# Conditioned decoder layer with windowed attention, forget-gate attention and gated MLP

A Trainium2 kernel in Tile, and a series of changes to it. Each change is traced through the code, then its result is given.

The 2048 tokens are handled as four blocks of 512. For each block `prep_tile` normalises the rows, `s1(n)` modulates and projects them, attention units (`swa`, `fox`) write `y_d[n]`, and `s3(n)` does the output projection, the gated residual, the second norm, the MLP and the final store. Each fp32 operand of the dense matmuls is split into an F32R high part and a remainder, and three matmuls per pair accumulate in PSUM. PSUM is shared by three tags, `"d"` with four slots, `"s"` with three and `"o"` with one, while SBUF tiles rotate through tags such as `"t"`, `"hh"`, `"hl"`, `"act"` and `"w"`. Tile derives the semaphores from the traced reads and writes; the PE stream is held in code order by `manual_schedule`, and DVE and SP are held so inside `first_groups`.

## The inputs

The reference program's inputs, by name, type and shape:

~~~text
x: float32 [1, 2048, 1024]
c: float32 [1, 1024]
w_ada: float32 [1024, 6144]
b_ada: float32 [6144]
g_attn: float32 [1024]
w_in: float32 [1024, 2312]
b_f: float32 [8]
sinks: float32 [8]
w_out: float32 [1024, 1024]
g_mlp: float32 [1024]
w_up: float32 [1024, 5632]
conv_w: float32 [3, 5632]
conv_b: float32 [5632]
w_down: float32 [2816, 1024]
g_final: float32 [1024]
~~~

## The kernel

This version passes the check below. Parts that the changes do not touch are left out, as marked.

~~~python
from contextlib import ExitStack, nullcontext
import concourse.bass as bass
import concourse.tile as tile
from concourse import mybir
from concourse.masks import make_identity
from concourse._compat import with_exitstack
F32 = mybir.dt.float32
F32R = mybir.dt.float32r
BF16 = mybir.dt.bfloat16
AF = mybir.ActivationFunctionType
ALU = mybir.AluOpType
AX = mybir.AxisListType
P = 128
D = 1024
S = 2048
TB = 512
NB = S // TB
KT = D // P
HD = 64
NH = 8
DFF = 2816
NF = DFF // P
EPS = 1e-6
BIG = 1e30
NT = 10
RM = [1.0, 1.1, 1.0, 1.2]
GAPS = [1.5, 1.5, 1.2, 1.5]
FG = 3
NW = 1 + (FG > 0)
FL = 3
FK = 4
WS = 10
KEEP = (0, 1)
DEPTH = 2
PB = 3
SD = 1
AD = 0
HOOKS = (13, 17, 20)
KB = 6
VB = 5
CB = 0
CN = 3
CS0 = 1
CS1 = 2
EH = 6
MY = 1
QB = 3
MXB = 2
MMB = 1
WIDE = 2
LOOK = 2
ACB = 2
TAS = [1.5, 3, 4, 2]
TBS = [1.2, 1.6, 1.2, 1.6]
OTAILS = [3, 3, 2, 3]
TC_ = 3.0
LATS = [0, 2, 2, 2]
SGAPS = [1.3, 0.4, 1.6, 0.7]
ALTS = [1, 4, 1, 4, 2, 2]
B1S = [6, 7.5, 9, 3]
B2S = [0, 3, 3, 1]
AHEADS = [3, 2, 2, 2]
MRG = 1.0
OUT_ORDER = [4, 5, 6, 7, 0, 1, 2, 3]
@with_exitstack
def tile_decoder_layer(
    ctx: ExitStack,
    tc: tile.TileContext,
    x: bass.AP,
    c: bass.AP,
    w_ada: bass.AP,
    b_ada: bass.AP,
    g_attn: bass.AP,
    w_in_c: bass.AP,
    w_in_v0: bass.AP,
    w_in_v1: bass.AP,
    w_in_h0: bass.AP,
    w_in_h1: bass.AP,
    b_f: bass.AP,
    sinks: bass.AP,
    w_out: bass.AP,
    g_mlp: bass.AP,
    w_up: bass.AP,
    conv_w: bass.AP,
    conv_b: bass.AP,
    w_down: bass.AP,
    g_final: bass.AP,
    out: bass.AP,
):
    nc = tc.nc
    xs = x[0]
    ys = out[0]
    cp = ctx.enter_context(tc.tile_pool(name="cp", bufs=1))
    dr = ctx.enter_context(tc.tile_pool(name="dr", bufs=1, space=bass.MemoryType.DRAM))
    wp = ctx.enter_context(tc.tile_pool(name="wp", bufs=2))
    hp = ctx.enter_context(tc.tile_pool(name="hp", bufs=KT))
    ap = ctx.enter_context(tc.tile_pool(name="ap", bufs=NF))
    tp = ctx.enter_context(tc.tile_pool(name="tp", bufs=9))
    sp = ctx.enter_context(tc.tile_pool(name="sp", bufs=8))
    at = ctx.enter_context(tc.tile_pool(name="at", bufs=2))
    pd = ctx.enter_context(tc.tile_pool(name="pd", bufs=4, space=bass.MemoryType.PSUM))
    pa = ctx.enter_context(tc.tile_pool(name="pa", bufs=1, space=bass.MemoryType.PSUM))
    def r32(a):
        return a.bitcast(F32)
    def pscale(o, i, s):
        nc.scalar.activation(o, i, AF.Copy, scale=s)
    def dense_ps(w=512):
        t = pd.tile([P, 512], F32, tag="d", name="d")
        return t[:, :w]
    nc.scalar.preload_act_table_set("exp_and_others")
    ctx.enter_context(tc.manual_schedule(engines={mybir.EngineType.PE}))
    def side_ps(w=512):
        t = pa.tile([P, 512], F32, tag="s", name="sd", bufs=3)
        return t[:, :w]
    ident = cp.tile([P, P], F32, tag="ident", name="ident")
    make_identity(nc, ident)
    ones = cp.tile([P, P], F32, tag="ones", name="ones")
    nc.vector.memset(ones, 1.0)
    tri = cp.tile([P, P], F32, tag="tri", name="tri")
# ... lines 120 to 124 left out
    cmask = cp.tile([P, P], F32, tag="cmask", name="cmask")
# ... lines 126 to 130 left out
    dist = cp.tile([P, 256], F32, tag="dist", name="dist")
# ... lines 132 to 143 left out
    mhalf = cp.tile([P, 4], F32, tag="mhalf", name="mhalf")
    nc.vector.memset(mhalf, -0.5)
    bfr = cp.tile([P, 4, NH], F32, tag="bfr", name="bfr")
    nsink = cp.tile([P, NH], F32, tag="nsink", name="nsink")
    def small_loads():
        nc.sync.dma_start(bfr, b_f[None, None, :].to_broadcast([P, 4, NH]))
        nc.sync.dma_start(nsink, sinks[None, :].to_broadcast([P, NH]))
        nc.vector.tensor_scalar(nsink, nsink, -1.0, None, ALU.mult)
    def columns_load(src, n):
        t = tp.tile([n, P], F32, tag="t", name="colraw")
        nc.sync.dma_start(t, src)
        return t
    def columns(src, n, name, t=None):
        if t is None:
            t = columns_load(src, n)
        ps = side_ps(n)
        nc.tensor.transpose(ps, t, ident[:n, :n])
        o = cp.tile([P, n], F32, tag=name, name=name)
        nc.vector.tensor_copy(o, ps)
        return o
    mod = cp.tile([P, 48], F32, tag="mod", name="mod")
    scl = cp.tile([P, 16], F32, tag="scl", name="scl")
    def ada_chunk(i, accs):
        acc = ap.tile([P, 512], F32, tag="act", name="acc")
        for k in range(KT):
            w = ap.tile([P, 512], F32, tag="act", name="wada")
            with behind():
                nc.sync.dma_start(w, w_ada[i, k])
            ada_step(acc, w, k)
            yield
        accs.append(acc)
    def ada_pair(i, k, acc):
        w = at.tile([P, 2, 256], F32, tag="t", name="wada2", bufs=NT)
        nc.sync.dma_start(w, w_ada[i, k].rearrange("p (s n) -> p s n", s=2))
        ada_step(acc, w.rearrange("p s n -> p (s n)"), k)
    def ada_step(acc, w, k):
        if k == 0:
            nc.vector.tensor_scalar(acc, w, cc[:, 0:1], 1.0, ALU.mult, ALU.mult)
        else:
            nc.vector.scalar_tensor_tensor(
                acc, w, cc[:, k : k + 1], acc, ALU.mult, ALU.add
            )
    def mod_cols(accs, j0):
        n = 4 * len(accs)
        ps = side_ps(n)
        for j in range(n):
            nc.tensor.matmul(
                ps[:, j : j + 1], accs[j // 4][:, (j % 4) * P : (j % 4 + 1) * P],
                ones[:, 0:1], start=True, stop=True,
            )
        nc.vector.tensor_add(mod[:, j0 : j0 + n], ps, bada[:, j0 : j0 + n])
    ga_d = dr.tile([2, D], F32, tag="gad", name="gad")
    def mod_rows(accs, j0, dst):
        for i, a in enumerate(accs):
            ps = side_ps()
            nc.tensor.matmul(ps, ones, a, start=True, stop=True)
            b = tp.tile([P, 512], F32, tag="t", name="badar")
            lo = j0 * P + i * 512
            nc.sync.dma_start(b[0:1, :], b_ada[None, lo : lo + 512])
            nc.vector.tensor_add(b[0:1, :], ps[0:1, :], b[0:1, :])
            if dst == 1:
                nc.vector.tensor_scalar(b[0:1, :], b[0:1, :], 0.5, None, ALU.mult)
            nc.sync.dma_start(ga_d[dst : dst + 1, i * 512 : (i + 1) * 512], b[0:1, :])
    def brow(src, name, pool=ap, tag="act", bufs=NF):
        b = pool.tile([P, 512], F32, tag=tag, name=name, bufs=bufs)
        nc.sync.dma_start(b, src.to_broadcast([P, 512]))
        return b
    late = {}
    def first_groups():
        rows = ready.pop(0)
        xts = []
        for k in range(KT):
            if k % 4 == 2:
                ps = pa.tile([P, 512], F32, tag="o", name="o0")
            else:
                ps = side_ps()
            transposes(ps, rows, k)
            xt = ap.tile([P, TB], F32, tag="act", name="xt")
            nc.scalar.copy(xt, ps)
# ... lines 223 to 225 left out
        for tag, bufs in (("s", 3), ("o", 1), ("s", 3))[:FG]:
            acc.append(pa.tile([P, 512], F32, tag=tag, name="acc0", bufs=bufs))
        def shape(i, a):
            ps = side_ps(4)
            for j in range(4):
# ... lines 231 to 257 left out
        for i in range(5):
            sums = None
            if i < 4:
                sums = ap.tile([P, 512], F32, tag="act", name="acc")
# ... lines 262 to 288 left out
    def prologue_late():
        srcs = [(g_mlp, KT, "gml")]
        srcs += [(conv_w[t], 2 * NF, f"cw{t}") for t in range(3)]
        srcs += [(conv_b, 2 * NF, "cb")]
        raws = []
        for src, n, name in srcs:
            raws.append(columns_load(src.rearrange("(k p) -> k p", p=P), n))
            yield 0.0, 3.0
        yield 0.0, 12.0
        for (src, n, name), t in zip(srcs, raws):
            late[name] = columns(None, n, name, t)
            yield 0.1, 1.0
    def prologue_later():
        for chunks in ((4, 5), range(6, 10), (10, 11)):
# ... lines 303 to 312 left out
            else:
# ... lines 314 to 317 left out
                late["mod"] = True
    def woven(side, extra, every):
        for i, event in enumerate(side):
            yield event
            if i % every == every - 1:
                next(extra, None)
        while "gate" not in late:
            next(extra)
    def scratch(shape, dt, name):
        return [dr.tile(shape, dt, tag=f"{name}{n}", name=f"{name}{n}") for n in range(NB)]
# ... lines 328 to 333 left out
    def split_w(raw, shape):
        wh = wp.tile(shape, F32R, tag="w", name="wh", bufs=WS)
        wl = wp.tile(shape, F32R, tag="w", name="wl", bufs=WS)
        if flow["split"] == len(reqs) - 1 or flow["split"] in calm:
            n = shape[1] // 2
            for a in (slice(0, n), slice(n, 2 * n)):
                nc.scalar.copy(wh[:, a, :], raw[:, a, :])
                nc.vector.tensor_sub(wl[:, a, :], raw[:, a, :], r32(wh[:, a, :]))
        else:
            nc.scalar.copy(wh, raw)
            nc.vector.tensor_sub(wl, raw, r32(wh))
        return wh, wl
    def behind():
        return tc.issue_after(flow["last"]) if "last" in flow else nullcontext()
# ... lines 348 to 350 left out
    kept, mode = {}, {}
    def want(shape, srcs, key=None, use=None):
        if use is not None:
            mode[len(reqs)] = (key, use)
        reqs.append((shape, srcs))
    def load_kept(i, shape, key):
        pair = []
        for a in range(2):
            w = wp.tile(shape, F32R, tag="w", name="wkh" if a == 0 else "wkl", bufs=WS)
            flow["last"] = nc.sync.dma_start(r32(w), kept[key][a]).ins
            pair.append(w)
        parts[i] = tuple(pair)
    def store_kept(pair, shape, key):
        d = dr.tile([2] + list(shape), F32, tag=f"ws{key}", name=f"ws{key}")
        for a in range(2):
            nc.sync.dma_start(d[a], r32(pair[a]))
        kept[key] = d
    def feed(loads, splits):
        while flow["loaded"] < min(loads, len(reqs)):
            i = flow["loaded"]
            shape, srcs = reqs[i]
            key, use = mode.get(i, (None, "raw"))
            if use == "load":
                load_kept(i, shape, key)
            else:
                raws[i] = wp.tile(shape, F32, tag="w", name="wr", bufs=WS)
                for dst, src in srcs:
                    flow["last"] = nc.sync.dma_start(raws[i][dst], src).ins
            flow["loaded"] += 1
        while flow["split"] < min(splits, len(reqs)):
            i = flow["split"]
            key, use = mode.get(i, (None, "raw"))
            if use != "load":
                parts[i] = split_w(raws.pop(i), reqs[i][0])
                if use == "store":
                    store_kept(parts[i], reqs[i][0], key)
            flow["split"] += 1
    def weights():
        i = flow["used"]
        feed(i + (FL if i in raws or i + 2 not in mode or mode[i + 2][1] != "load" else FK), i + 2)
        flow["used"] += 1
        return parts.pop(i)
    def want_s1(n):
        if n == 0:
            for k2 in range(KT // 2):
                for w in (w_in_h0, w_in_h1)[:NW]:
                    want([P, 2, w.shape[3]], [((slice(None),), w[k2])])
        cols = []
        for i in range(4):
            if n > 0:
                cols += [768 + i * P, 1280 + i * P]
            elif i >= FG:
                cols += [1280 + i * P]
        def want_cols(cols):
            for col in cols:
                want([P, KT, P], [((slice(None),), w_in_c[col // P - (col > 640)])])
        want_cols(cols)
        for ch in range(2):
            wd = 320 + 8 * ch
            for k0, nk in ((0, 3), (3, 3), (6, 2)):
                srcs = [((slice(None),), (w_in_v0, w_in_v1)[ch][:, k0 : k0 + nk, :])]
                want([P, nk, wd], srcs)
        want_cols([i * P for i in range(5)])
    def use_of(n, key):
        if key not in first_use:
            first_use[key] = KEEP[len(first_use) % len(KEEP)]
        at0 = first_use[key]
        return "load" if n > at0 else "store" if n == at0 else "raw"
    first_use = {}
    def want_rows(src, order, n, name):
        for half in range(2):
            for k2 in [k // 2 for k in order if k % 2 == 0]:
                key = f"{name}{half}_{k2}"
                want([P, 2, 512], [((slice(None),), src[half, k2])], key, use_of(n, key))
    def want_s3(n):
        want_rows(w_out, OUT_ORDER, n, "o")
        calm.update(range(len(reqs) - CB, len(reqs) + CN))
        for f in range(NF):
            for ci in (f, NF + f):
                key = f"u{ci}"
                want([P, KT, P], [((slice(None),), w_up[ci])], key, use_of(n, key))
        want_rows(w_down, range(NF), n, "d")
    def sumsq(row, out, junk=None):
        if junk is None:
            junk = tp.tile([P, 512], F32, tag="t", name="junk")
        nc.scalar.activation(junk, row, AF.Square, scale=D ** -0.5, accum_out=out)
    def rsqrt(ss):
        rs = sp.tile([P, 1], F32, tag="rs", name="rs")
        nc.gpsimd.tensor_scalar(rs, ss[:, 0:1], ss[:, 1:2], EPS, ALU.add, ALU.add)
        nc.gpsimd.tensor_tensor(rs, rs, mhalf[:, 0:1], ALU.pow)
        return rs
    def sums():
        return sp.tile([P, 2], F32, tag="ss", name="ss", bufs=12)
    def rms(halves):
        ss = sums()
        for i, r in enumerate(halves):
            sumsq(r, ss[:, i : i + 1])
        return rsqrt(ss)
    def load_rows(pool, tag, src, n, t, half, name):
        r = pool.tile([P, 512], F32, tag=tag, name=name)
        nc.sync.dma_start(
            r, src[n * TB + t * P : n * TB + (t + 1) * P, half * 512 : (half + 1) * 512]
        )
        return r
    def transposes(ps, rows, k):
        for t, row in enumerate(rows):
            nc.tensor.transpose(
                ps[:, t * P : (t + 1) * P],
                row[k // 4][:, (k % 4) * P : (k % 4 + 1) * P], ident,
            )
        return ps
    def modulate_one(hh, hl, ps, k, a0, s0):
        raw = tp.tile([P, TB], F32, tag="t", name="hraw")[:, : ps.shape[1]]
        nc.scalar.activation(
            raw, ps, AF.Identity, bias=mod[:, s0 + k : s0 + k + 1],
            scale=scl[:, a0 + k : a0 + k + 1],
        )
        pscale(hh, raw, 1.0)
        nc.vector.tensor_sub(hl, raw, r32(hh))
    def h_pair(hh, hl, k, name="h"):
        if k not in hh:
            hh[k] = hp.tile([P, TB], F32R, tag="hh", name=name + "h")
            hl[k] = hp.tile([P, TB], F32R, tag="hl", name=name + "l")
        return hh[k], hl[k]
    def lazy_h(rows, a0, s0, parts=1):
        hh, hl = {}, {}
        made = [0] * parts
        nt, w = 4 // parts, TB // parts
        def need(k, part=0, side=False):
            c = slice(part * w, (part + 1) * w)
            while made[part] <= min(k, KT - 1):
                j = made[part]
                a, b = h_pair(hh, hl, j)
                ps = side_ps(w) if side else dense_ps(w)
                transposes(ps, rows[part * nt : (part + 1) * nt], j)
                modulate_one(a[:, c], b[:, c], ps, j, a0, s0)
                made[part] += 1
        return hh, hl, need
    deferred = []
    def run_deferred():
        while deferred:
            deferred.pop(0)()
    def prep_tile(n, t):
        with behind():
            row = [load_rows(ap, "act", xs, n, t, i, "xrow") for i in range(2)]
        rs = rms(row)
        for r in row:
            pscale(r, r, rs)
        ready.setdefault(n, []).append(row)
    def prep(n):
        for t in range(4):
            prep_tile(n, t)
    ready, early = {}, {}
    def store_group(ps, dst, r0, scale):
        th = tp.tile([P, TB], F32R, tag="t", name="qh")
        tl = tp.tile([P, TB], F32R, tag="t", name="ql")
        nc.scalar.activation(th, ps, AF.Copy, scale=scale)
        nc.vector.scalar_tensor_tensor(tl, ps, scale, r32(th), ALU.mult, ALU.subtract)
        nc.sync.dma_start(dst[0, r0 : r0 + P, :], r32(th))
        nc.sync.dma_start(dst[1, r0 : r0 + P, :], r32(tl))
    def log1p(e):
        z = sp.tile([P, 4, NH], F32, tag="lz", name="lz", bufs=1)
        z2 = sp.tile([P, 4, NH], F32, tag="lz2", name="lz2", bufs=1)
        nc.vector.tensor_scalar(z, e, 2.0, None, ALU.add)
        nc.vector.reciprocal(z, z)
        nc.vector.tensor_mul(z, z, e)
        nc.vector.tensor_mul(z2, z, z)
        nc.vector.tensor_scalar(e, z2, 1.0 / 17, None, ALU.mult)
        for k in range(15, 1, -2):
            nc.vector.scalar_tensor_tensor(e, e, 1.0 / k, z2, ALU.add, ALU.mult)
        nc.vector.scalar_tensor_tensor(e, e, 1.0, z, ALU.add, ALU.mult)
        nc.vector.tensor_scalar(e, e, 2.0, None, ALU.mult)
    def s1(n):
        if n == 0:
            need = None
            with tc.manual_schedule(engines={mybir.EngineType.DVE, mybir.EngineType.SP}):
                hh, hl = first_groups()
        else:
            hh, hl, need = early.pop(n) if n in early else lazy_h(ready.pop(n), 0, 0)
            need(2)
            yield 1.3
            yield "B", 1.0
        def group(col, dst, r0, scale, ahead=None):
            wh, wl = weights()
            ps = dense_ps()
            for k in range(KT):
                if ahead is not None:
                    ahead(k + 2)
                for i, (a, b) in enumerate(((wh, hh), (wh, hl), (wl, hh))):
                    nc.tensor.matmul(
                        ps, a[:, k, :], b[k],
# ... lines 542 to 553 left out
        lf = sp.tile([P, 4, NH], F32, tag="lf", name="lf", bufs=1)
        for ch in range(2):
# ... lines 556 to 572 left out
            s5 = tp.tile([P, 4, 2, HD], F32R, tag="t", name="vst5")
            for t in range(4):
                st = tp.tile([P, 4, 2, HD], F32R, tag="t", name="vst")
# ... lines 576 to 585 left out
        na = sp.tile([P, 4, NH], F32, tag="na", name="na", bufs=1)
# ... lines 587 to 591 left out
        def sums_of_gates():
# ... lines 593 to 595 left out
            bc = cp.tile([P, 4 * (n + 1), NH], F32, tag=f"bc{n}", name="bc")
            tot = sp.tile([P, NH], F32, tag="tot", name="tot", bufs=2)
# ... lines 598 to 623 left out
    def load_q(n, r0, t0, g, w):
        qt = at.tile([P, 2, g, w], F32R, tag="q", name="q", bufs=QB)
        for u in range(2):
            for i in range(g):
                nc.sync.dma_start(
                    r32(qt[u * HD : (u + 1) * HD, :, i, :]),
                    q_d[n][:, r0 + i * HD : r0 + (i + 1) * HD, t0 : t0 + w].rearrange(
                        "a d t -> d a t"
                    ),
                )
        return qt
    def split(src, e0=0):
        ph = at.tile([P, 512], F32R, tag="ph", name="ph", bufs=PB)
        pl = at.tile([P, 512], F32R, tag="pl", name="pl", bufs=PB)
        nc.scalar.copy(ph[:, e0:], src[:, e0:])
        nc.vector.tensor_sub(pl[:, e0:], src[:, e0:], r32(ph[:, e0:]))
        return ph, pl
    def swa(n):
        units = []
        for jj in range(2):
            st = {}
            def setup(jj=jj, st=st):
                kks, vvs = [], []
                for hf in range(2):
                    kk = at.tile([P, TB], F32R, tag="kk", name="kka", bufs=KB)
                    vv = at.tile([P, 4, P], F32R, tag="vv", name="vva", bufs=VB)
# ... lines 650 to 668 left out
            def slopes(jj=jj, st=st):
                alis = []
                for g2 in range(2):
                    al = at.tile([P, 2, 256], F32, tag="mx", name="ali", bufs=MXB)
                    for g in range(2):
                        pscale(al[:, g, :], dist, -(2.0 ** -(jj * 4 + g2 * 2 + g + 1)))
                    alis.append(al)
                st["alis"] = alis
# ... lines 677 to 679 left out
    def swa_unit(n, jj, j, st, setup, slopes):
# ... lines 681 to 685 left out
        def pair(g2):
            if g2 == 0:
                sm["nm"] = sp.tile([P, 4], F32, tag="nm4", name="nm4")
                sm["ls"] = sp.tile([P, 4], F32, tag="ls4", name="ls4")
# ... lines 690 to 693 left out
            tt2 = at.tile([P, 2, 256], F32, tag="t", name="tsw", bufs=NT)
# ... lines 695 to 697 left out
            ps2 = pa.tile([P, 2, 256], F32, tag="s", name="s", bufs=3)
# ... lines 699 to 721 left out
            es = sp.tile([P, 4], F32, tag="es", name="es")
# ... lines 723 to 729 left out
        def before():
            if j == 0:
                setup()
            st["q", j] = [
                load_q(n, (jj * 4 + g2 * 2) * HD, j * P, 2, P) for g2 in range(2)
            ]
        blks = [1] if first else [0, 1]
        pos = {}
        def group(b):
            pt = pa.tile([P, 512], F32, tag="s", name="pt", bufs=3)
# ... lines 740 to 745 left out
            def pv():
                if b == blks[0]:
                    pos[0] = pa.tile([P, 512], F32, tag="o", name="o")
                po = pos[0]
                v = st["vvs"][j // 2][:, j % 2 + b, :]
                nc.tensor.matmul(po, v, ph, start=(b == blks[0]), stop=False)
                nc.tensor.matmul(po, v, pl, start=False, stop=(b == 1))
                if b == 1:
                    finish(po, y_d[n][jj * 256 : (jj + 1) * 256, lo : lo + P].rearrange(
                        "(g e) t -> e g t", e=HD))
# ... lines 756 to 761 left out
    def finish(po, dst):
        yo = tp.tile([HD, 512], F32, tag="t", name="yo")
        nc.scalar.copy(yo, po[HD:P, :])
        nc.vector.tensor_add(yo, po[0:HD, :], yo)
        nc.sync.dma_start(dst, yo.rearrange("e (g t) -> e g t", g=4))
    turns = {"sub": 0, "acc": 0}
    def adder(every, key):
        turns[key] += 1
        return nc.vector
    def fox(n, h):
        st = {}
        wide = n < WIDE
        def setup():
            st["kks"], st["vvs"] = [], []
            for m in range(n + 1):
                kk = at.tile([P, TB], F32R, tag="kk", name="kkb", bufs=KB)
                vv = at.tile([P, 4, P], F32R, tag="vv", name="vvb", bufs=VB)
# ... lines 779 to 790 left out
        def load_parts(pr):
# ... lines 792 to 797 left out
            for a in range(2):
                qt = at.tile([P, TB], F32R, tag="q", name="q", bufs=QB)
# ... lines 800 to 810 left out
    def fox_unit(n, h, pr, w, st, before):
# ... lines 812 to 824 left out
        def bias(kb):
            return biases[n][:, kb, h : h + 1]
        def low(c0):
            return min(c0, w - 256)
        def keep_max(tt, c0):
            if len(tts) == 2 and not c0:
                sm["mx"] = at.tile([P, 512], F32, tag="mx", name="mx", bufs=MXB)
                nc.vector.tensor_tensor(sm["mx"], tts[0], tt, ALU.max)
            elif len(tts) > 1:
                if len(tts) == 2:
                    sm["mx"] = at.tile([P, 512], F32, tag="mx", name="mx", bufs=MXB)
# ... lines 836 to 846 left out
        def score(g):
            tt = at.tile([P, 512], F32, tag="t", name="t", bufs=NT)
            tts.append(tt)
            ps = pa.tile([P, 512], F32, tag="s", name="s", bufs=3)
# ... lines 851 to 874 left out
        def columns_max():
            ps = pa.tile([P, 4, P], F32, tag="s", name="mt", bufs=3)
            for u in range(nj):
                nc.tensor.transpose(ps[:, u, :], sm["mx"][:, u * P : (u + 1) * P], ident)
            sm["m"] = sp.tile([P, 4], F32, tag="m", name="m")
            nc.vector.tensor_reduce(sm["m"][:, :nj], ps[:, :nj, :], AX.X, ALU.max)
        def over_rows(c):
            ps = pa.tile([P, 512], F32, tag="s", name="mb", bufs=3)
            for u in range(nj):
                nc.tensor.transpose(
                    ps[:, u * P : (u + 1) * P], c[:, u : u + 1].to_broadcast([P, P]), ident
                )
            return ps
        def exps():
            mm = at.tile([P, 512], F32, tag="mm", name="mm", bufs=MMB)
            nc.scalar.copy(mm[:, :w], over_rows(sm["m"])[:, :w])
            for g, parts in enumerate(steps):
# ... lines 892 to 904 left out
                elif g == 1:
                    sm["acc"] = at.tile([P, 512], F32, tag="acc", name="acc", bufs=ACB)
# ... lines 907 to 915 left out
        def sums_of_rows():
            ps = pa.tile([P, 4, P], F32, tag="s", name="lt", bufs=3)
# ... lines 918 to 924 left out
            rl = sm["rl"] = sp.tile([P, 4], F32, tag="rl", name="rl")
# ... lines 926 to 930 left out
        def group(g):
            c = low(steps[g][0][2]) if per == 1 else 0
            ph, pl = split(tts[g], c)
            def pv():
                if g == 0:
                    sm["o"] = pa.tile([P, 512], F32, tag="o", name="o")
# ... lines 937 to 948 left out
                if g == len(steps) - 1:
                    yo = tp.tile([HD, 512], F32, tag="t", name="yo")
# ... lines 951 to 970 left out
    def prime(n):
        units = [u for h in range(NH) for u in fox(n, h)] + swa(n)
        units[0]["before"]()
        units[0]["before"] = None
        primed[n] = units
# ... lines 976 to 988 left out
        def wait_of(j):
            u = units[j]
            if j not in done:
                return 1e9
            return done[j] + (u["turns"][0][1] if u["turns"] else u["lat"]) - clock[0]
# ... lines 994 to 1039 left out
    halo = cp.tile([P, 2 * NF, 2], F32, tag="halo", name="halo")
    def rowmm(order, get, half, ahead, tail=2, hook=None, got=None):
        acc = [dense_ps() for _ in range(4)]
        n_k = len(order)
        got = {} if got is None else got
        keys = [(h, k) for h in range(2) for k in order]
        def mm(t, k, w, parts, i):
            ts = slice(t * P, (t + 1) * P)
            wh, wl = w
            ah, al = parts
            for l, r in ((ah, wh), (ah, wl), (al, wh)):
                nc.tensor.matmul(
                    acc[t], l[:, ts], r[:, k % 2, :],
                    start=(i == 0 and l is ah and r is wh),
                    stop=(i == n_k - 1 and l is al),
                )
# ... lines 1056 to 1086 left out
    def yprep(n, part):
        if part == 0:
            ready["y", n] = ({}, {})
        yh, yl = ready["y", n]
        for k in OUT_ORDER[4 * part : 4 * part + 4]:
            raw = ap.tile([P, TB], F32, tag="act", name="yraw")
            nc.sync.dma_start(raw, y_d[n][k * P : (k + 1) * P, :])
            a, b = h_pair(yh, yl, k, "y")
            pscale(a, raw, 1.0)
            nc.vector.tensor_sub(b, raw, r32(a))
    def s3(n, after=()):
# ... lines 1098 to 1100 left out
        yh, yl = ready.pop(("y", n))
        rows = []
        for t in range(4):
            rows.append([load_rows(ap, "act", xs, n, t, i, "x1row") for i in range(2)])
        sss = []
        extra = late["extra"]
        seen = 0
        for half in range(2):
            cs = slice(half * 512, half * 512 + 512)
            gb = brow(ga_d[0:1, cs], "gb1")
            tail = OTAILS[n] if half == 1 else 2
            for r in rowmm(OUT_ORDER, lambda k: (yh[k], yl[k]), half, AHEADS[n], tail):
                if not isinstance(r, list):
                    yield r
                    next(extra, None)
                    seen += 1
                    if seen == 6:
                        run_deferred()
            for t in range(4):
                tmp = tp.tile([P, 512], F32, tag="t", name="gtmp")
                row = rows[t][half]
                nc.vector.tensor_mul(tmp, r[t], gb)
                adder = nc.vector
                adder.tensor_add(row, row, tmp)
                nc.sync.dma_start(x1_d[n][t * P : (t + 1) * P, cs], row)
                if half == 0:
                    sss.append(sums())
                sumsq(row, sss[t][:, half : half + 1], tmp)
                if half == 1:
                    rs = rsqrt(sss[t])
                    pscale(rows[t][0], rows[t][0], rs)
                    nc.scalar.activation(tmp, row, AF.Copy, scale=rs)
                    rows[t][1] = tmp
        while "mod" not in late:
            next(extra)
        yield "B", B1S[n]
        h2h, h2l, need = lazy_h(rows, 8, 24, 2)
        need(2, 0)
        yield 1.3
# ... lines 1140 to 1144 left out
        def get(k):
            if "h" in tails:
                ah, al = h_pair({}, {}, k, "t")
            else:
                ah = tp.tile([P, TB], F32R, tag="t", name="ah")
                al = tp.tile([P, TB], F32R, tag="t", name="al")
            nc.scalar.copy(ah, acts[k])
            nc.vector.tensor_sub(al, acts[k], r32(ah))
            return ah, al
        for f in range(NF):
# ... lines 1155 to 1159 left out
            def up(ps, w, k, hf, hn):
                c = slice(hf * TB // hn, (hf + 1) * TB // hn)
                for i, (a, b) in enumerate(((0, h2h), (0, h2l), (1, h2h))):
                    nc.tensor.matmul(
                        ps[:, c], w[a][:, k, :], b[k][:, c],
                        start=(k == 0 and i == 0), stop=(k == KT - 1 and i == 2),
                    )
            if f == 0:
                ws = [weights(), weights()]
                ups = [dense_ps(), dense_ps()]
                for hf in range(2):
                    for part in range(2):
                        for k in range(KT):
                            need(k + 2, hf)
                            if hf == 0 and part == 1:
                                need(k // 2, 1)
                            up(ups[part], ws[part], k, hf, 2)
                            if k % 4 == 3:
                                yield 1.3
            for part in range(2):
# ... lines 1180 to 1189 left out
                u = tp.tile([P, TB], F32, tag="u", name="u", bufs=3)
# ... lines 1191 to 1212 left out
            e = tp.tile([P, TB], F32, tag="t", name="e")
            nc.scalar.activation(e, g, AF.Tanh, scale=0.5)
            nc.vector.tensor_mul(a, a, g)
            act = ap.tile([P, TB], F32, tag="act", name="act")
            nc.vector.scalar_tensor_tensor(act, e, 1.0, a, ALU.add, ALU.mult)
            acts.append(act)
        pre = {}
        def mid(part):
            half = pre["half"]
            if half == 0 and part == 0:
# ... lines 1223 to 1252 left out
        for half in range(2):
# ... lines 1254 to 1264 left out
            def gate(t, adder):
                row = pre["rows"][t][1]
                tmp = tp.tile([P, 512], F32, tag="t", name="gtmp2")
                nc.vector.tensor_mul(tmp, r[t], pre["gb"])
                adder.tensor_add(row, row, tmp)
                return pre["rows"][t]
            def store(t, row, i):
                nc.sync.dma_start(
                    ys[n * TB + t * P : n * TB + (t + 1) * P, i * 512 : (i + 1) * 512], row
                )
            def finish_rows(t, rs, pair, i0=0):
                for i in range(i0, 2):
                    nc.vector.scalar_tensor_tensor(
                        pair[i], pair[i], rs, pre["gf"][i], ALU.mult, ALU.mult
                    )
                    store(t, pair[i], i)
            if half == 0:
                for t in range(4):
                    tmp = tp.tile([P, 512], F32, tag="t", name="gtmp2")
# ... lines 1284 to 1303 left out
                def finish_one(t):
                    sumsq(pairs[t][1], sss[t][:, 1:2])
                    finish_rows(t, rsqrt(sss[t]), pairs[t])
# ... lines 1307 to 1309 left out
    def chain(*gens):
        for g in gens:
            yield from g
    def merge(main, side, ratio):
        done_m = done_s = 0.0
        since, need = 1e9, 0.0
        for main_event in main:
# ... lines 1317 to 1330 left out
            ):
                try:
                    cost, need = next(side)
                    done_s += cost
                    spent += cost + (need if bubble else 0.0)
                    clock[0] += cost
                    since = 0.0
                except StopIteration:
                    side = None
        if side is not None:
            for cost, need in side:
                clock[0] += cost
    def att_cost(n):
        return MRG * (44.0, 72.0, 97.0, 124.0)[n]
    order = [("s1", 0), ("s1", 1), ("s1", 2), ("s3", 0), ("s1", 3), ("s3", 1), ("s3", 2),
             ("s3", 3)]
    for (kind, n), alt in zip(order, (0, 1, 1, 2, 3, 3, 4, 5)):
        if kind == "s1":
            want_s1(n)
        else:
# ... lines 1351 to 1355 left out
    prep(0)
    cc = columns(None, KT, "cc", c_raw)
    ce = cp.tile([P, KT], F32, tag="ce", name="ce")
    nc.scalar.activation(ce, cc, AF.Exp, scale=-1.0)
    nc.vector.tensor_scalar(ce, ce, 1.0, None, ALU.add)
    nc.vector.reciprocal(ce, ce)
    nc.vector.tensor_mul(cc, cc, ce)
    bada = columns(None, 48, "bada", b_raw)
    gat = columns(None, KT, "gat", g_raw)
    late["extra"] = prologue_later()
    merge(s1(0), prologue_late(), 1.0)
# ... lines 1367 to 1371 left out
_INS = [
    "x", "c", "w_ada", "b_ada", "g_attn", "w_in", "b_f", "sinks", "w_out",
    "g_mlp", "w_up", "conv_w", "conv_b", "w_down", "g_final",
]
def _laid_out(inputs, np):
    def columns(w):
        return w.reshape(KT, P, -1, P).transpose(2, 1, 0, 3)
    def rows(w):
        return w.reshape(-1, 2, P, 2, 512).transpose(3, 0, 2, 1, 4)
    def head(w):
        return w.reshape(KT // 2, 2, P, -1).transpose(0, 2, 1, 3)
    def by_partition(w):
        return w.reshape(KT, P, -1).transpose(1, 0, 2)
    out = {}
    for name in _INS:
        a = np.asarray(inputs[name])
        if name == "w_ada":
            first = a[:, : 2 * D].reshape(KT, P, 2, 4, 256).transpose(3, 0, 1, 2, 4)
            rest = a[:, 2 * D :].reshape(KT, P, 8, 512).transpose(2, 0, 1, 3)
            out[name] = np.concatenate([first.reshape(4, KT, P, 512), rest])
        elif name == "w_in":
            out["w_in_c"] = columns(np.concatenate([a[:, :640], a[:, 768:1792]], axis=1))
            out["w_in_v0"] = by_partition(np.concatenate([a[:, 640:768], a[:, 1792:1984]], axis=1))
            out["w_in_v1"] = by_partition(a[:, 1984:2312])
            out["w_in_h0"] = head(a[:, 768:1280])
            out["w_in_h1"] = head(a[:, 1280 : 1280 + FG * P])
        elif name in ("w_out", "w_down"):
            out[name] = rows(a)
        elif name == "w_up":
            out[name] = columns(a)
        else:
            out[name] = a
    return {name: np.ascontiguousarray(a) for name, a in out.items()}
_OUTS = [((1, S, D), "float32")]
def kernel(**inputs):
    import numpy as _np
    import concourse.bacc as _bacc
    import concourse.tile as _tile
    from concourse import mybir as _mybir
    from concourse.bass_utils import run_bass_kernel_spmd as _run
    nc = _bacc.Bacc(
        "TRN2", target_bir_lowering=False, num_devices=1, dynamic_dma_scratch_size=1024
    )
    arrays, args = {}, {}
    for name, a in _laid_out(inputs, _np).items():
        arrays[f"in_{name}_dram"] = a
        args[name] = nc.dram_tensor(
            f"in_{name}_dram", a.shape, _mybir.dt.from_np(a.dtype), kind="ExternalInput"
        ).ap()
    for i, (shape, dtype) in enumerate(_OUTS):
        dt = _mybir.dt.from_np(_np.dtype(dtype))
        args["out"] = nc.dram_tensor(f"out_{i}_dram", shape, dt, kind="ExternalOutput").ap()
    with _tile.TileContext(nc, schedule_with_timeline_sim=True) as tc:
        tile_decoder_layer(tc, **args)
    r = _run(nc, [arrays], core_ids=[0])
    got = tuple(r.results[0][f"out_{i}_dram"] for i in range(len(_OUTS)))
    return got[0]
~~~

## The check

Each version is built for the chip and then run in the instruction-level simulator with its race detector on. The run must end, and the outputs must be finite and agree with the reference within bounds. A version can fail by a data race (a PSUM bank conflict among them), a semaphore race, a deadlock, NaN or inf, wrong values, a read of memory that it has not written, or a refusal by the build. The simulator fills memory that was never written with NaN and refuses most reads of bytes that still belong to an earlier tile. Tile gives a tile its slot at its first write; tiles of one tag take their slots in the order in which the code first writes them, while other ready work may be reordered; a deadlock over slots is found when the kernel is built.

## Change 1, to the kernel above

~~~diff
--- before.py
+++ after.py
@@ -495,7 +495,10 @@
             row = [load_rows(ap, "act", xs, n, t, i, "xrow") for i in range(2)]
         rs = rms(row)
         for r in row:
-            pscale(r, r, rs)
+            if n == 0:
+                nc.vector.tensor_scalar(r, r, rs, None, ALU.mult)
+            else:
+                pscale(r, r, rs)
         ready.setdefault(n, []).append(row)
     def prep(n):
         for t in range(4):
~~~

For block 0, `prep_tile` now multiplies the two row halves by `rs` with `nc.vector.tensor_scalar` in place, where `pscale` on ScalarE did so before. Two things are to be checked: whether the in-place multiply by the `[P, 1]` operand `rs` gives the rows that `pscale` gave, and whether the added VectorE work of `prep(0)` fits the manual DVE order that `first_groups` sets without a circular wait.

`rms(row)` squares the two `[128, 512]` halves into `ss[:, 0:1]` and `ss[:, 1:2]`, and `rsqrt` adds both columns. So `rs` exists only after both unscaled halves have been read. `tensor_scalar(r, r, rs, None, ALU.mult)` has one tensor input, and its output pattern equals its input pattern, so each element is read before it is replaced. The Trainium skill, page "VectorE: DVE Perf Modes", states fp32 arithmetic inside and a `[P, 1]` operand read per partition. The result is the product `r * rs` that `AF.Copy` with `scale=rs` gave.

`prep(0)` stands before `merge(s1(0), prologue_late(), 1.0)`, and the manual DVE and SP region is entered only inside `s1(0)`, around `first_groups()`. The eight multiplies are therefore traced ahead of that region. Each waits for its load, two ScalarE squares and two GpSimd operations, and writes a tile that already has its slot. None of these waits on an instruction of `first_groups`, while its transposes wait on the multiplies. The edges run one way, and no circle forms.

Verdict: it passes the check.

Result: the version passed the check.

## Change 2, to the kernel above

This one passes the check and is taken as given; a later change starts from it.

~~~diff
--- before.py
+++ after.py
@@ -61,6 +61,7 @@
 B2S = [0, 3, 3, 1]
 AHEADS = [3, 2, 2, 2]
 MRG = 1.0
+AHEAD = 400
 OUT_ORDER = [4, 5, 6, 7, 0, 1, 2, 3]
 @with_exitstack
 def tile_decoder_layer(
~~~

## Change 3, on top of change 2

~~~diff
--- before.py
+++ after.py
@@ -105,11 +105,12 @@
         return a.bitcast(F32)
     def pscale(o, i, s):
         nc.scalar.activation(o, i, AF.Copy, scale=s)
+    def first():
+        return tc.high_priority(offset=AHEAD)
     def dense_ps(w=512):
         t = pd.tile([P, 512], F32, tag="d", name="d")
         return t[:, :w]
     nc.scalar.preload_act_table_set("exp_and_others")
-    ctx.enter_context(tc.manual_schedule(engines={mybir.EngineType.PE}))
     def side_ps(w=512):
         t = pa.tile([P, 512], F32, tag="s", name="sd", bufs=3)
         return t[:, :w]
@@ -1118,20 +1119,20 @@
                     if seen == 6:
                         run_deferred()
             for t in range(4):
-                tmp = tp.tile([P, 512], F32, tag="t", name="gtmp")
-                row = rows[t][half]
-                nc.vector.tensor_mul(tmp, r[t], gb)
-                adder = nc.vector
-                adder.tensor_add(row, row, tmp)
-                nc.sync.dma_start(x1_d[n][t * P : (t + 1) * P, cs], row)
-                if half == 0:
-                    sss.append(sums())
-                sumsq(row, sss[t][:, half : half + 1], tmp)
-                if half == 1:
-                    rs = rsqrt(sss[t])
-                    pscale(rows[t][0], rows[t][0], rs)
-                    nc.scalar.activation(tmp, row, AF.Copy, scale=rs)
-                    rows[t][1] = tmp
+                with first() if half == 1 else nullcontext():
+                    tmp = tp.tile([P, 512], F32, tag="t", name="gtmp")
+                    row = rows[t][half]
+                    nc.vector.tensor_mul(tmp, r[t], gb)
+                    nc.vector.tensor_add(row, row, tmp)
+                    if half == 0:
+                        sss.append(sums())
+                    sumsq(row, sss[t][:, half : half + 1], tmp)
+                    nc.sync.dma_start(x1_d[n][t * P : (t + 1) * P, cs], row)
+                    if half == 1:
+                        rs = rsqrt(sss[t])
+                        nc.vector.tensor_scalar(rows[t][0], rows[t][0], rs, None, ALU.mult)
+                        nc.scalar.activation(tmp, row, AF.Copy, scale=rs)
+                        rows[t][1] = tmp
         while "mod" not in late:
             next(extra)
         yield "B", B1S[n]
~~~

The manual PE schedule is dropped, and the half-1 gating loop in `s3` gets raised priority, a later `x1_d` store and a VectorE scaling of `rows[t][0]`. Two things are to be checked: whether PE instructions in scheduler order still get their `"s"`, `"o"` and `"d"` slots without a circular wait, and whether in `up` each half's matmuls on `ups[part]` finish before the other half's `start` clears that bank's bits.

PSUM has three `"s"` slots, one `"o"` and four `"d"`. Within a tag, slots are taken in code order, so the k-th `"s"` tile needs its predecessors written and k−3 of them released. A release is never undone, and early work cannot take a slot out of turn. The deleted `manual_schedule` only kept neighbouring PE instructions in code order, and `first()` only chooses among ready ones. The gating loop writes `tmp`, `ss` and `rs` tiles in the same sequence, and the in-place `tensor_scalar` on `rows[t][0]` takes no slot and follows that tile's half-0 store by a tracked dependency. Everything that could start in the version it starts from still can.

`ups[part]` is 512 fp32 columns, one bank. Half 0 puts 8 × 3 = 24 matmuls into columns 0:256, half 1 puts 24 into 256:512, each group with one `start`. The Trainium skill, page "PSUM — Partial Sum Buffer", says such a start clears the bits of the whole bank. Tile orders accesses to one PSUM tensor by bank, so half 0's 24 precede half 1's start. Only bits are cleared, and the finished sums stay.

Verdict: it passes the check.

Result: the version passed the check.

## Change 4, on top of change 3

~~~diff
--- before.py
+++ after.py
@@ -497,7 +497,10 @@
             row = [load_rows(ap, "act", xs, n, t, i, "xrow") for i in range(2)]
         rs = rms(row)
         for r in row:
-            pscale(r, r, rs)
+            if n == 0:
+                nc.vector.tensor_scalar(r, r, rs, None, ALU.mult)
+            else:
+                pscale(r, r, rs)
         ready.setdefault(n, []).append(row)
     def prep(n):
         for t in range(4):
~~~

For block 0, `prep_tile` scales its rows by `rs` with `nc.vector.tensor_scalar` instead of `pscale`, in the version whose PE order is left to the scheduler. Two things are to be checked: whether the manual DVE and SP order in `first_groups` can complete with these multiplies on VectorE and PE unpinned, and whether the transposes of `ready[0]` read each row only after its in-place multiply.

`prep(0)` is traced before `merge(s1(0), prologue_late(), 1.0)`, and the `with` naming DVE and SP encloses only `first_groups()`. The eight multiplies wait for eight SP loads, eight ScalarE squares and, per row pair, two GpSimd operations in `rsqrt`. `behind()` adds at most an edge to a DMA already traced. Each multiply writes in place, so it asks for no slot. Nothing in this chain waits on PE or on a DVE instruction inside the region. The rows are finished whatever order PE takes, and the region's own order meets no new wait behind it.

`ready.setdefault(n, []).append(row)` keeps the same tile handles, and `first_groups` takes them with `ready.pop(0)`. `transposes(ps, rows, k)` reads `row[k // 4]`, four rows for each of eight `k`, 32 reads. Every one is traced after the multiply of that tile, so Tile orders it after DVE's write. That data edge does not come from the PE order. The chain is load, both squares, `rs`, multiply, transpose, and each row is read scaled.

Verdict: it passes the check.

Result: the version passed the check.

## Change 5, to the kernel above

~~~diff
--- before.py
+++ after.py
@@ -108,7 +108,6 @@
         t = pd.tile([P, 512], F32, tag="d", name="d")
         return t[:, :w]
     nc.scalar.preload_act_table_set("exp_and_others")
-    ctx.enter_context(tc.manual_schedule(engines={mybir.EngineType.PE}))
     def side_ps(w=512):
         t = pa.tile([P, 512], F32, tag="s", name="sd", bufs=3)
         return t[:, :w]
@@ -168,7 +167,7 @@
         for k in range(KT):
             w = ap.tile([P, 512], F32, tag="act", name="wada")
             with behind():
-                nc.sync.dma_start(w, w_ada[i, k])
+                nc.sync.dma_start(w, w_ada[i - 1, k])
             ada_step(acc, w, k)
             yield
         accs.append(acc)
~~~

The manual PE schedule is removed, and `ada_chunk` loads `w_ada[i - 1, k]` in place of `w_ada[i, k]`. Two things are to be checked: whether PE instructions in scheduler order obtain the `"s"`, `"o"` and `"d"` PSUM slots without a circular wait, and whether `w_ada[i - 1, k]` holds the 512 columns that `mod_cols` and `mod_rows` take chunk `i` to be.

The tags `"s"`, `"o"` and `"d"` have three, one and four slots, given in code order within a tag. A tile needs its predecessors written and enough of them released, and no instruction undoes either. Removing `manual_schedule` deletes order edges between PE instructions and adds none, while the data edges remain. No circular wait arises from it.

`_laid_out` puts four slices of `first` ahead of `rest`, which starts at column 2048, so `w_ada[i]` for `i` from 4 holds columns `i*512`. `prologue_later` walks chunks 4 to 11. With `i - 1`, chunk 4 multiplies `cc` into columns 768:1024 and 1792:2048 instead of 2048:2560, and chunk 6 into 2560:3072 instead of 3072:3584. The biases `bada[:, j0 : j0 + n]` and `b_ada[None, lo : lo + 512]` keep their own positions, so weights and bias no longer match.

`s3` reads the damaged gate through `brow(ga_d[0:1, cs], "gb1")` and the damaged shift through `mod` from column 24, which is 3072 / 128. Indices 3 to 10 stay inside the tensor, so the values are finite, ordered and wrong in every block.

Verdict: it gives wrong values.

Result: the version gave wrong values.

~~~text
output 0 (1, 2048, 1024): relative error 1.367e+00 (under 2e-2 is asked for); farthest at (0, 1186, 125): 8.351666450500488 for -3.4215312004089355
~~~
